# A change to a kernel

A Trainium2 kernel in raw Bass. Each change is traced through the code before it is run; then its result is given, and at the end why.

## The inputs

From the reference program:

~~~python
D_MODEL = 2048
BATCH = 1
SEQ = 256
DEPTH = 1
DEC_BATCH = 1
DEC_SEQ = 32
PAST_LEN = 256
CHUNK = 64
NORM_EPS = 1e-6
H_A = 16
HD_A = 64
D_A = H_A * HD_A
W_LORA = 64
A_LORA = 64
G_LORA = 160
LNX_EPS = 64e-5
A_COLS = 3 * D_A + W_LORA + A_LORA + G_LORA
H_B = 8
N_KV_B = 2
G_B = H_B // N_KV_B
HD_B = 128
D_B = H_B * HD_B
H_I = 16
D_I = 64
TOPK_MAX = 256
Q_BLOCK = 128
REL_BUCKETS = 32
REL_MAX_DIST = 128
N_MEM = 256
H_M = 4
HD_M = 256
D_M = H_M * HD_M
N_BRANCH = 3
IN_SIZES = (A_COLS, D_B, N_KV_B * HD_B, N_KV_B * HD_B, H_I * D_I, D_I, H_I, D_M, N_BRANCH * D_MODEL)
D_IN = sum(IN_SIZES)
N_GROUPS = 4
EXPERTS_PER_GROUP = 4
N_EXPERTS = N_GROUPS * EXPERTS_PER_GROUP
TOP_K_INNER = 2
D_EXPERT = 512
kernel_name = 'hybrid_rwkv7_dsa_memxattn_hmoe_stream_step'
~~~

The reference program's inputs, by name, type and shape:

~~~text
x_prompt: float32 [1, 256, 2048]
x_sample: float32 [1, 32, 2048]
cache_dsa_k: float32 [1, 1, 256, 2, 128]
cache_dsa_v: float32 [1, 1, 256, 2, 128]
cache_idx_k: float32 [1, 1, 256, 64]
state_rwkv_shift: float32 [1, 1, 1, 3360]
state_rwkv_wkv: float32 [1, 1, 16, 64, 64]
cache_mem_k: float32 [1, 1, 256, 4, 256]
cache_mem_v: float32 [1, 1, 256, 4, 256]
mem_prompt: float32 [1, 256, 2048]
rel_bias: float32 [32, 8]
g_attn: float32 [1, 2048]
w_in: float32 [1, 2048, 13168]
rwkv_mu: float32 [1, 3360]
rwkv_w0: float32 [1, 1024]
rwkv_w_dec: float32 [1, 64, 1024]
rwkv_a0: float32 [1, 1024]
rwkv_w_a: float32 [1, 64, 1024]
rwkv_w_g: float32 [1, 160, 1024]
rwkv_k_k: float32 [1, 1024]
rwkv_k_a: float32 [1, 1024]
rwkv_r_k: float32 [1, 16, 64]
rwkv_lnx_w: float32 [1, 1024]
rwkv_lnx_b: float32 [1, 1024]
g_mem: float32 [1, 2048]
w_mem_kv: float32 [1, 2048, 2048]
p_a: float32 [1, 1024, 2048]
p_b: float32 [1, 1024, 2048]
p_m: float32 [1, 1024, 2048]
w_o: float32 [1, 2048, 2048]
g_ffn: float32 [1, 2048]
w_grp: float32 [1, 2048, 4]
b_grp: float32 [1, 4]
w_rt: float32 [1, 2048, 16]
b_rt: float32 [1, 16]
w1: float32 [1, 16, 2048, 512]
w3: float32 [1, 16, 2048, 512]
w2: float32 [1, 16, 512, 2048]
g_final: float32 [2048]
~~~

## The kernel

This version passes the check below. Parts that the changes do not touch are left out, as marked.

~~~python
import concourse.bass as bass
from concourse import mybir
from contextlib import ExitStack
F32 = mybir.dt.float32
ALU = mybir.AluOpType
ACT = mybir.ActivationFunctionType
AX = mybir.AxisListType
P = 128
D = 2048
KC = D // P
TP, TS = 256, 32
T = TP + TS
HD_A = 64
D_A = 1024
A_COLS = 3 * D_A + 64 + 64 + 160
H_HEADS = D_A // HD_A
PAIRS = D_A // P
CH = 64
NCH = TP // CH + 1
TPAD = NCH * CH
H_B, HD_B, N_KV = 8, 128, 2
H_I, D_I = 16, 64
H_M, HD_M = 4, 256
PAST = 256
LS = PAST + TS
N_MEM = 256
EXPERTS, D_E = 16, 512
LOGITS = 4 + EXPERTS
SLOTS = 64
EPS = 1e-6
LNX_EPS = 64e-5
DECAY = 0.6065306597126334
NEG = -1.0e30
TAKEN = -3.0e38
C_Q = A_COLS
C_IK = C_Q + 1024 + 512 + 1024
C_MQ = C_IK + 80
C_G = C_MQ + 1024
Z_R, Z_K, Z_V, Z_LORA, Z_GL = 0, 8, 16, 24, 25
Z_Q, Z_KB, Z_VB, Z_IQ, Z_IK, Z_MQ = 27, 35, 37, 39, 47, 48
NZ = 56
TOK = ((0, 128), (128, 128), (256, 32))
RING = 4
STRIP = 256
K_ID, K_BLK, K_ONE, K_M2, K_ID64, K_M1T, K_LV = 0, 128, 256, 384, 512, 576, 640
K_TRI, K_IOTA, K_SEL2 = 1024, 1152, 1216
NCONST = 1344
BW = 640
E_W = 512
VEC_IN = (("g_attn", 16), ("g_mem", 16), ("g_ffn", 16), ("g_final", 16), ("rwkv_mu", 27),
          ("rwkv_w0", 8), ("rwkv_a0", 8), ("rwkv_k_k", 8), ("rwkv_k_a", 8), ("rwkv_r_k", 8),
          ("rwkv_lnx_w", 8), ("rwkv_lnx_b", 8), ("state_rwkv_shift", 27), ("b_grp", 4), ("b_rt", 16), ("w4", 4))
N_VEC_IN = sum(n for _, n in VEC_IN)
def constants():
# ... lines 55 to 81 left out
    w4 = np.tile(np.array([4, 3, 2, 1], np.float32), (P, 1))
    return c, b, w4, vis
def build(nc, a, o):
    ctx = ExitStack()
    with ctx:
        def sb(name, n):
            return ctx.enter_context(nc.sbuf_tensor(name, [P, n], F32))
        def cut(t, at, *shape):
            n = 1
            for x in shape:
                n *= x
            v = t[:, at:at + n]
            if len(shape) == 2:
                v = v.rearrange("p (a b) -> p a b", a=shape[0])
            if len(shape) == 3:
                v = v.rearrange("p (a b c) -> p a b c", a=shape[0], b=shape[1])
            return v
        def sem(name):
            return ctx.enter_context(nc.semaphore(name))
        uT_t = sb("uT", KC * T)
        Z_t = sb("Z", NZ * T)
        ring = [sb(f"ring{s}", KC * STRIP) for s in range(RING)]
        CON = sb("CON", NCONST)
        VEC = sb("VEC", 512)
        SC = sb("SC", 11840)
        uT = cut(uT_t, 0, KC, T)
        Z = cut(Z_t, 0, NZ, T)
        rslot = [cut(ring[s], 0, KC, STRIP) for s in range(RING)]
        ident = CON[:, K_ID:K_ID + P]
        blk = CON[:, K_BLK:K_BLK + P]
        ones = CON[:, K_ONE:K_ONE + P]
        id64 = CON[:, K_ID64:K_ID64 + CH]
        bank = [ctx.enter_context(nc.psum_tensor(f"bank{b}", [P, 512], F32)) for b in range(8)]
# ... lines 115 to 123 left out
        X = [cut(Z_t, D * n, D) for n in range(5)]
        muT = cut(Z_t, 5 * D, KC, N_MEM)
        XROWS = (128, 128, 32, 128, 128)
# ... lines 127 to 136 left out
        E = cut(SC, 0, H_B, E_W)
        kTs = cut(SC, 4096, N_KV, LS)
        kvt = cut(SC, 4672, 3, 512)
# ... lines 140 to 143 left out
        ikw = cut(SC, 8064, 3, 80)
# ... lines 145 to 154 left out
        MX = cut(SC, 0, KC, T)
        rw = [4608]
        zz = [Z_KB * T]
        def work(*shape):
            n = 1
            for x in shape:
                n *= x
            if rw[0] + n <= 11840:
                v = cut(SC, rw[0], *shape)
                rw[0] += n
                return v
            assert zz[0] + n <= Z_MQ * T, (rw, zz, shape)
            v = cut(Z_t, zz[0], *shape)
            zz[0] += n
            return v
        Gm = work(NCH, 2, P)
        TT = work(2, NCH, CH)
        PM = work(NCH, CH)
        RA = work(NCH, 2, CH)
# ... lines 174 to 188 left out
        U = work(CH)
# ... lines 190 to 193 left out
        SF = work(2, CH)
        mgs = work(2, T)
        NK = cut(NK_t, 0, PAIRS, T)
# ... lines 197 to 199 left out
        def g0_tile(n):
            return (Z_V if n % 2 else Z_K) + n // 2
        mring = [cut(ring[s], 0, KC * STRIP) for s in range(4)] + [cut(SC, 0, 4096), cut(SC, 4096, 4096)]
        HB = cut(SC, 8192, 4, T)
# ... lines 204 to 206 left out
        sq = cut(SC, 8192 + 9 * T, 2, T)
        XR = [cut(Z_t, 0 + D * n, D) for n in range(3)]
        u2T = cut(Z_t, 3 * D, KC, T)
        GB = cut(Z_t, 3 * D + KC * T, EXPERTS, T)
        wr = cut(Z_t, 15360, KC, LOGITS)
        RT = cut(Z_t, 15680, 384)
        lgt = cut(RT, 0, 3, LOGITS)
        YO = cut(Z_t, 0, 3, D)
        hT = uT
        u2k = cut(Z_t, 0, 3, D)
        XG = cut(Z_t, 3 * D + KC * T, KC, P)
        HS = [cut(Z_t, 3 * D + KC * T + KC * P + 4 * P * x, 4, P) for x in range(2)]
# ... lines 219 to 221 left out
        GP = cut(SC, 8192 + 9 * T, T)
        sel = cut(SC, 8192 + 10 * T, 3, P)
        selg = cut(SC, 8192 + 10 * T + 3 * P, 3, P)
        AS, RK, CNT = cut(RT, 256, 3, EXPERTS), cut(RT, 304, 3, EXPERTS), RT[:, 352:352 + EXPERTS]
        gate_t = cut(RT, 208, 3, EXPERTS)
        flag = ctx.enter_context(nc.sbuf_tensor("flag", [P, 1], mybir.dt.int32))
        dram_bias = nc.dram_tensor("bias_rows", (H_B, P, BW), F32, kind="Internal").ap()
        dram_gate = nc.dram_tensor("gate_rows", (EXPERTS, T), F32, kind="Internal").ap()
        S = {}
        def s(name):
            if name not in S:
                S[name] = sem(name)
            return S[name]
        full = [s(f"ring_full{x}") for x in range(RING)]
        mfull = [s(f"moe_full{x}") for x in range(6)]
        ENGINES = 4
        N_TR = 32 + 16
        def few_tokens(eng):
            eng.wait_ge(s("flag_done"), 1)
            return eng.value_load(flag[0:1, 0:1], min_val=0, max_val=T)
        def prime(eng, *names):
            for name in names:
                eng.sem_inc(s(name), 1)
        def primed(n):
            return n + 1
        def settle(eng):
            eng.sem_inc(s("settled"), 1)
        def phase_end(eng, k):
            eng.drain()
            eng.sem_inc(s(f"phase{k}_done"), 1)
        def phase_wait(eng, k):
            eng.wait_ge(s(f"phase{k}_done"), ENGINES)
        N_MEMS, N_MQ, N_QI = 8, 4, 10
        R_MQ = N_MEMS
        R_Q = R_MQ + N_MQ
        R_ODD = R_Q + N_QI
        R_A = R_ODD + 2
        R_PAIR = R_A + 12
        R_PA = R_PAIR + 4 * PAIRS
        R_WO = R_PA + 4
        R_END = R_WO + 8
        N_Z = 2 * (R_A - R_MQ)
        A_TILES = 24
        N_Q_MEM = 3 * len(TOK) * H_M
        assert N_Q_MEM + len(TOK) * (4 + 2 * H_B) == 4 * A_TILES
        def ends(quarter):
            return [quarter // 4] if quarter % 4 == 3 else []
        def mem_ends(n):
            return ends(3 * n - 1) if n else [], ends(3 * n), ends(3 * n + 1)
        UNITS = ((0, "gb", 0), (1, "pb", 0), (0, "gb", 1), (1, "pb", 1), (2, "gm", 0), (1, "pm", 0),
                 (2, "gm", 1), (1, "pm", 1), (3, "ga", 0), (3, "ga", 1))
        MG_LAST = (3, 8, 7, 10)
        GATES = [sum(k[0] == "g" for _, k, _ in UNITS[:u + 1]) for u in range(10)]
        PRODS = [u + 1 - g for u, g in enumerate(GATES)]
        w_in = a["w_in"][0]
# ... lines 277 to 279 left out
        def _(sp):
            def load(dst, src, name):
                return sp.dma_start(dst, src).then_inc(s(name), 16)
# ... lines 283 to 286 left out
            def freed(n):
                if n < R_MQ:
                    return s("mkv_mm"), 2 * (n + 1)
                if n < R_PAIR:
                    return s("z_mm"), 2 * (n - R_MQ + 1)
                if n < R_PA:
                    j, q = divmod(n - R_PAIR, 4)
                    return s("mg_mm"), 10 * j + MG_LAST[q]
                if n < R_WO:
                    return s("pa_mm"), 4 * (n - R_PA + 1)
                return s("wo_mm"), 2 * (n - R_WO + 1)
            def strip(n, src):
                sl = n % RING
                if n >= RING:
                    sp.wait_ge(*freed(n - RING))
                for d_, s_ in src(sl):
                    sp.dma_start(d_, s_).then_inc(full[sl], 16)
            def halves(w, col):
                v = kview(w)
                return lambda sl: [(rslot[sl][:, 8 * h:8 * h + 8, :], v[:, 8 * h:8 * h + 8, bass.ds(col, STRIP)])
                                   for h in range(2)]
            for n in range(N_MEMS):
                strip(n, halves(a["w_mem_kv"][0], n * STRIP))
            sp.wait_ge(s("xT_done"), 1)
            load(mks[:, :, :], a["cache_mem_k"][0, 0].rearrange("(t p) h d -> p t (h d)", p=P), "mks_in")
            load(mvs[:, :, :], a["cache_mem_v"][0, 0].rearrange("(t p) h d -> p t (h d)", p=P), "mvs_in")
            sp.wait_ge(s("mkv_done"), primed(16))
            for n, name in ((0, "mem_k"), (1, "mem_v")):
                sp.dma_start(o[name].rearrange("(t p) n -> p t n", p=P),
                             mkv[:, :, D_A * n:D_A * (n + 1)]).then_inc(s("out_mem"), 16)
            for q in range(4):
                strip(R_MQ + q, halves(w_in, C_MQ + q * STRIP))
            for q in range(N_QI):
                strip(R_Q + q, halves(w_in, C_Q + q * STRIP))
            strip(R_ODD, halves(w_in, 12 * STRIP))
# ... lines 322 to 324 left out
            with sp.Fori(0, 3) as it:
                for q in range(4):
                    sp.wait_ge(s("z_mm"), 8 * it + 2 * (R_A - RING + q - R_MQ + 1))
                    settle(sp)
                    for d_, s_ in halves(w_in, (4 * it + q) * STRIP)(q):
                        sp.dma_start(d_, s_).then_inc(full[q], 16)
            def merge_strips(j, q):
                if q != 1:
                    return halves(w_in, j * STRIP + (C_G + {0: 1, 2: 2, 3: 0}[q] * D))
                return lambda sl: [(rslot[sl][:, 8 * h:8 * h + 8, :], kview(a[w][0])[:, :, bass.ds(j * STRIP, STRIP)])
                                   for h, w in enumerate(("p_b", "p_m"))]
# ... lines 336 to 355 left out
            def half(w, e, h):
                if w == "w2":
                    return 4, v2[:, :, bass.ds(e, 1), 1024 * h:1024 * h + 1024].rearrange("p c e n -> p c (e n)")
                return KC, {"w1": v1, "w3": v3}[w][:, :, bass.ds(e, 1), h * STRIP:h * STRIP + STRIP].rearrange("p c e n -> p c (e n)")
            def fill(q, w, e, h):
                c, src = half(w, e, h)
                sp.dma_start(mring[q].rearrange("p (c n) -> p c n", c=c), src).then_inc(mfull[q], 16)
            UP = (("w1", 0), ("w3", 0), ("w1", 1), ("w3", 1))
# ... lines 364 to 370 left out
                    def after(name, n):
                        if not isinstance(n, int) or n > 0:
                            sp.wait_ge(s(name), n)
                            settle(sp)
# ... lines 375 to 402 left out
                        sp.wait_ge(s("o_mm"), 16 * e - (8 if h == 0 else 0))
                        settle(sp)
                        fill(4 + h, "w2", e, h)
            sp.wait_ge(s("y_done"), 3)
            sp.dma_start(o["y_p"].rearrange("(t p) n -> p t n", p=P), YO[:, 0:2, :]).then_inc(s("out_y"), 16)
            sp.dma_start(o["y_s"], YO[0:TS, 2, :]).then_inc(s("out_y"), 16)
            sp.wait_ge(s("out_mem"), 32)
            sp.wait_ge(s("out_kv"), 112)
            sp.wait_ge(s("out_wkv"), 32 * PAIRS)
            sp.wait_ge(s("out_y"), 32)
        @block.gpsimd
        def _(pool):
            prime(pool, "so_free")
# ... lines 416 to 419 left out
            def pload(dst, src, name):
                return pool.dma_start(dst, src).then_inc(s(name), 16)
# ... lines 422 to 433 left out
            for h in range(H_B):
                src = bass.AP(tensor=dram_bias.tensor, offset=h * P * BW + 128, ap=[[BW - 1, P], [1, E_W]])
                pload(E[:, h, :], src, "E_in")
            pool.wait_ge(s("kvt_done"), 3)
            for n, (k_, v_) in enumerate((("dsa_k_p", "dsa_v_p"), ("dsa_k_s", "dsa_v_s"))):
                for kv, name in ((0, k_), (1, v_)):
                    if n == 0:
                        pool.dma_start(o[name].rearrange("(t p) d -> p t d", p=P),
                                     kvt[:, 0:2, 256 * kv:256 * kv + 256]).then_inc(s("out_kv"), 16)
                    else:
                        pool.dma_start(o[name], kvt[0:TS, 2, 256 * kv:256 * kv + 256]).then_inc(s("out_kv"), 16)
            pool.dma_start(o["idx_k_p"].rearrange("(t p) d -> p t d", p=P), ikw[:, 0:2, 0:64]).then_inc(s("out_kv"), 16)
            pool.dma_start(o["idx_k_s"], ikw[0:TS, 2, 0:64]).then_inc(s("out_kv"), 16)
            pool.wait_ge(s("mix_done"), 27)
            pool.dma_start(o["shift"], vec["last"]).then_inc(s("out_kv"), 16)
# ... lines 449 to 456 left out
            def pair_in(j):
                cs = bass.ds(j * P, P)
                if not isinstance(j, int):
                    pool.wait_ge(s("rw_lora"), j)
                pool.dma_start(lst[0:64, 0, :], a["rwkv_w_dec"][0][:, cs]).then_inc(s("rw_stage"), 16)
                pool.dma_start(lst[64:128, 0, :], a["rwkv_w_a"][0][:, cs]).then_inc(s("rw_stage"), 16)
                pool.dma_start(lst[:, 1, :], a["rwkv_w_g"][0][0:128, cs]).then_inc(s("rw_stage"), 16)
                pool.dma_start(lst[0:32, 2, :], a["rwkv_w_g"][0][128:160, cs]).then_inc(s("rw_stage"), 16)
                if not isinstance(j, int):
                    pool.wait_ge(s("rw_sini"), j)
                pool.dma_start(SIst, a["state_rwkv_wkv"][0, 0].rearrange("h v k -> (h v) k")[cs, :]).then_inc(s("rw_stage"), 16)
            def pair_out(j):
                pool.wait_ge(s("rw_so"), j + 1)
                for n, name in ((0, "wkv_p"), (1, "wkv_s")):
                    pool.dma_start(o[name][bass.ds(j * P, P), :], SOb[:, n, :]).then_inc(s("out_wkv"), 16)
                pool.wait_ge(s("out_wkv"), 32 * j + 32)
                pool.sem_inc(s("so_free"), 1)
# ... lines 474 to 483 left out
            with pool.Else():
                pool.wait_ge(s("gT_done"), 1)
                pool.dma_start(dram_gate, sq[0:EXPERTS, 0, :]).then_inc(s("gate_out"), 16)
                pool.wait_ge(s("gate_out"), 16)
                pool.dma_start(GB[:, :, :], dram_gate.rearrange("e t -> (e t)").partition_broadcast(P)).then_inc(s("GB_in"), 16)
        N_VEC = 1
        def full_count(lap):
            return 32 * (lap + 1)
        @block.tensor
        def _(pe):
            mm = nc.tensor.matmul
            pe.wait_ge(s("con_in"), 16)
            def transposes(n0, srcs, count, done):
                for c in range(KC):
                    b = 4 + c % 4
                    if n0 + c >= 4:
                        pe.wait_ge(s("tr_evac"), n0 + c - 3)
                    at = 0
                    for n in srcs:
                        r = XROWS[n]
                        ins = nc.tensor.transpose(bank[b][:, at:at + r], X[n][0:r, c * P:(c + 1) * P], ident[0:r, 0:r])
                        at += r
                    ins.then_inc(s("tr_mm"), 1)
            pe.wait_ge(s("x_scaled"), 5)
            transposes(0, (0, 1, 2), T, None)
            transposes(16, (3, 4), N_MEM, None)
            pe.wait_ge(s("tr_evac"), 32)
            with pe.Fori(0, 2) as it:
# ... lines 512 to 531 left out
            def project(wait_full, q, n_tiles, tile_no, widths=(P, P), rhs=uT, evac="z_evac", mmdone="z_mm", base=0):
                pe.wait_ge(full[q], wait_full)
                for t in range(n_tiles):
                    if not isinstance(tile_no, int) or tile_no + t >= 2:
                        pe.wait_ge(s(evac), tile_no + t - 1)
                    w = widths[t]
                    for c in range(KC):
                        ins = mm(bank[t][0:w, 0:T], rslot[q][:, c, sum(widths[:t]):sum(widths[:t]) + w], rhs[:, c, :],
                                 start=c == 0, stop=c == KC - 1)
                    ins.then_inc(s(mmdone), 1)
# ... lines 542 to 548 left out
            def a_mms(n):
                for _ in range(n):
                    i, k = todo_a.pop(0)
                    g, t = R_A + i // 2, i % 2
                    if k == 0:
                        if t == 0:
                            pe.wait_ge(full[g % 4], full_count(g // 4))
                        pe.wait_ge(s("z_evac"), N_Z + i - 1)
                    for c in range(4 * k, 4 * k + 4):
                        ins = mm(bank[t][:, 0:T], rslot[g % 4][:, c, P * t:P * t + P], uT[:, c, :], start=c == 0, stop=c == KC - 1)
                    if k == 3:
                        ins.then_inc(s("z_mm"), 1)
# ... lines 561 to 585 left out
            phase_end(pe, 3)
            phase_wait(pe, 3)
            for tt, (t0, tn) in enumerate(TOK):
                if tt:
                    pe.wait_ge(s("kvt_done"), tt)
                for k in range(4):
                    ins = nc.tensor.transpose(bank[2][0:tn, 128 * k:128 * k + 128], Z[:, Z_KB + k, t0:t0 + tn], ident)
                nc.tensor.transpose(bank[3][0:tn, 0:80], Z[0:80, Z_IK, t0:t0 + tn], ident[0:80, 0:80]).then_inc(s("kvt_mm"), 1)
            pe.wait_ge(s("past_in"), 112)
            pe.wait_ge(s("kvt_done"), 3)
            for half in range(2):
                ins = mm(bank[4][64 * half:64 * half + 64, 0:T], id64[0:64, :], Z[0:64, Z_IK, :], start=True, stop=True)
# ... lines 598 to 607 left out
            for tt, (t0, tn) in enumerate(TOK):
                L = TP if tt < 2 else LS
# ... lines 610 to 663 left out
                def merge_mms(n):
                    for _ in range(n):
                        four_mms(*todo.pop(0))
# ... lines 667 to 681 left out
                def unit_waits(u, q):
                    pe.wait_ge(full[q], 32 * j + full_count(R_PAIR // 4))
                    if u < 2:
                        pe.wait_ge(s("mg_exp"), primed(6 * j))
                    elif UNITS[u - 2][1][0] == "g":
                        pe.wait_ge(s("mg_exp"), primed(6 * j + GATES[u - 2]))
                    else:
                        pe.wait_ge(s("mg_prod"), primed(4 * j + PRODS[u - 2]))
# ... lines 690 to 803 left out
                        for c in range(KC):
                            ins = mm(bank[t][:, 0:T], rslot[q][:, c, P * t:P * t + P], MX[:, c, :], start=c == 0, stop=c == KC - 1)
                        ins.then_inc(s("wo_mm"), 1)
            pe.wait_ge(s("xr_in"), 48)
            for c in range(KC):
                if c >= 2:
                    pe.wait_ge(s("res_evac"), c - 1)
                for n, (t0, tn) in enumerate(TOK):
                    ins = nc.tensor.transpose(bank[2 + c % 2][:, t0:t0 + tn], XR[n][0:tn, P * c:P * c + P], ident[0:tn, 0:tn])
                ins.then_inc(s("res_mm"), 1)
            phase_end(pe, 6)
            def sum_squares(n0):
                for c in range(KC):
                    pe.wait_ge(s("sq"), n0 + c + 1)
                    ins = mm(bank[2][:, 0:T], ones, sq[:, c % 2, :], start=c == 0, stop=c == KC - 1)
                    ins.then_inc(s("sq_mm"), 1)
            phase_wait(pe, 6)
            sum_squares(0)
            pe.wait_ge(s("u2_done"), KC)
            pe.wait_ge(s("wr_in"), 16)
            for tt, (t0, tn) in enumerate(TOK):
                for c in range(KC):
                    ins = mm(bank[3][0:tn, 32 * tt:32 * tt + LOGITS], u2T[:, c, t0:t0 + tn], wr[:, c, :], start=c == 0, stop=c == KC - 1)
            ins.then_inc(s("rt_mm"), 1)
            n = 0
            for tt, (t0, tn) in enumerate(TOK):
                for c4 in range(4):
                    b = 4 + n % 2
                    if n >= 2:
                        pe.wait_ge(s("u2k_evac"), n - 1)
                    for c in range(4):
                        ins = nc.tensor.transpose(bank[b][0:tn, P * c:P * c + P], u2T[:, 4 * c4 + c, t0:t0 + tn], ident)
                    ins.then_inc(s("u2k_mm"), 1)
                    n += 1
            pe.wait_ge(s("gate_done"), 1)
            tri = CON[:, K_TRI:K_TRI + P]
            for tt, (t0, tn) in enumerate(TOK):
# ... lines 841 to 845 left out
            ins.then_inc(s("rank_mm"), 1)
            pe.wait_ge(s("u2k_evac"), 12)
            few = few_tokens(pe)
            with pe.If(few < SLOTS + 1):
                with pe.Fori(0, EXPERTS // 2) as i:
# ... lines 851 to 854 left out
                    for c4 in range(4):
                        if c4 >= 2:
                            pe.wait_ge(s("xg_evac"), 4 * i + c4 - 1)
                        for c in range(4):
                            for tt, (t0, tn) in enumerate(TOK):
# ... lines 860 to 919 left out
                        for f in range(4):
                            ins = mm(bank[b][:, 0:T], wv[:, f, P * (m_ % 8):P * (m_ % 8) + P], HB[:, f, :], start=f == 0, stop=f == 3)
                        ins.then_inc(s("o_mm"), 1)
            sum_squares(KC)
            n = 0
            for tt, (t0, tn) in enumerate(TOK):
                for c4 in range(4):
                    b = 4 + n % 4
                    pe.wait_ge(s("yT_done"), 4 * c4 + 4)
                    if n >= 4:
                        pe.wait_ge(s("tr_evac"), N_TR + n - 3)
# ... lines 931 to 935 left out
        def _(act):
            A = nc.scalar.activation
# ... lines 938 to 957 left out
            with act.Fori(0, 2) as it:
                for q in range(4):
                    for t in range(2):
                        act.wait_ge(s("mkv_mm"), 8 * it + 2 * q + t + 1)
                        A(mkv[:, t, bass.ds((4 * it + q) * STRIP, STRIP)], bank[t][:, 0:STRIP], ACT.Copy).then_inc(s("mkv_done"), 1)
            for n in range(16):
                act.wait_ge(s("tr_mm"), 32 + n + 1)
                A(mkT[:, n // 8, n % 8, :], bank[4 + n % 4][:, 0:N_MEM], ACT.Copy).then_inc(s("tr_evac"), 1)
            phase_end(act, 1)
            phase_wait(act, 1)
# ... lines 968 to 989 left out
            def a_evac(i):
                act.wait_ge(s("z_mm"), N_Z + i + 1)
                act.wait_ge(s("mix_done"), i + 2)
                A(zraw[:, 1 - i % 2, :], bank[i % 2][:, 0:T], ACT.Copy).then_inc(s("z_evac"), 1)
# ... lines 994 to 1023 left out
            for tt, (t0, tn) in enumerate(TOK):
                L = TP if tt < 2 else LS
# ... lines 1026 to 1058 left out
            with act.Fori(0, PAIRS) as j:
                def gate(u):
                    _, kind, t = UNITS[u]
                    act.wait_ge(s("mg_mm"), 10 * j + u + 1)
                    if kind == "ga":
                        dst = Z[:, bass.ds(j + (Z_V if t else Z_K), 1), :].rearrange("p a t -> p (a t)")
                    else:
                        dst = mgs[:, t, :]
                        act.wait_ge(s("mg_prod"), primed(4 * j + (0 if kind == "gb" else 1 + t)))
                    A(dst, bank[u % 2][:, 0:T], ACT.Tanh, scale=0.5).then_inc(s("mg_exp"), 1)
# ... lines 1069 to 1071 left out
                A(lw[:, 1, 0:T], bank[7][:, 0:T], ACT.Tanh, scale=0.5, bias=vec["ha0"][:, bass.ds(j, 1)])
                A(gg, bank[5][:, 0:T], ACT.Copy).then_inc(s("rw_lact"), 1)
                act.wait_ge(s("rw_cum"), j + 1)
                exv = ex.rearrange("p a (c t) -> p a c t", c=NCH)
# ... lines 1076 to 1079 left out
                act.drain()
                A(vec["ee"], exv[:, 0, :, CH - 1:CH].rearrange("p c t -> p (c t)"), ACT.Copy).then_inc(s("rw_exp"), 1)
                gate(0)
                act.wait_ge(s("rw_gram"), j + 1)
                A(tokm[:, 0:8, :], bank[6][:, :].rearrange("p (c t) -> p c t", c=8), ACT.Copy)
                A(tokm[:, 8:15, :], bank[7][:, 0:448].rearrange("p (c t) -> p c t", c=7), ACT.Copy).then_inc(s("rw_tok"), 1)
                for u in (2, 4, 6, 8):
                    gate(u)
                act.wait_ge(s("rw_mean"), j + 1)
                act.wait_ge(s("so_free"), primed(j))
                A(SOb, bank[6][:, 0:P].rearrange("p (n k) -> p n k", n=2), ACT.Copy).then_inc(s("rw_so"), 1)
                act.wait_ge(s("rw_var"), j + 1)
                A(t2, bank[3][:, 0:T], ACT.Sqrt, scale=1.0 / HD_A, bias=vec["eps"][:, 0:1]).then_inc(s("rw_std"), 1)
# ... lines 1093 to 1095 left out
            with act.Fori(0, 2) as it:
                for q in range(8):
                    act.wait_ge(s("wo_mm"), 8 * it + q + 1)
                    A(hT[:, bass.ds(8 * it + q, 1), :].rearrange("p a t -> p (a t)"), bank[q % 2][:, 0:T], ACT.Copy, scale=0.5).then_inc(s("wo_evac"), 1)
            phase_end(act, 6)
            for c in range(KC):
                act.wait_ge(s("res_evac"), c + 1)
                if c >= 2:
                    act.wait_ge(s("sq_mm"), c - 1)
                A(sq[:, c % 2, :], hT[:, c, :], ACT.Square).then_inc(s("sq"), 1)
            act.wait_ge(s("mean_sq"), 2)
            A(rstd, rstd, ACT.Sqrt).then_inc(s("root"), 1)
            act.wait_ge(s("rt_a"), 1)
            A(cut(RT, 64, 3, 4), cut(RT, 64, 3, 4), ACT.Exp)
            A(cut(RT, 80, 3, 1), cut(RT, 80, 3, 1), ACT.Exp).then_inc(s("rt_b"), 1)
            n = 0
            for tt, (t0, tn) in enumerate(TOK):
                for c4 in range(4):
                    act.wait_ge(s("u2k_mm"), n + 1)
                    A(u2k[0:tn, tt, 512 * c4:512 * c4 + 512], bank[4 + n % 2][0:tn, :], ACT.Copy).then_inc(s("u2k_evac"), 1)
                    n += 1
            few = few_tokens(act)
            with act.If(few < SLOTS + 1):
                with act.Fori(0, EXPERTS // 2) as i:
                    act.wait_ge(s("gp_mm"), i + 1)
                    A(GP, bank[3][:, 0:T], ACT.Copy).then_inc(s("gp_evac"), 1)
                    for c4 in range(4):
                        act.wait_ge(s("xg_mm"), 4 * i + c4 + 1)
                        A(XG[:, 4 * c4:4 * c4 + 4, :], bank[c4 % 2][:, :].rearrange("p (a b) -> p a b", a=4), ACT.Copy).then_inc(s("xg_evac"), 1)
                    for x in range(2):
                        act.wait_ge(s("hp_mm"), 4 * i + 2 * x + 2)
                        act.wait_ge(s("hs_done"), 2 * i + x) if x else act.wait_ge(s("sc_add"), primed(16 * i))
                        A(sgx, bank[2 + x][:, 0:256], ACT.Sigmoid).then_inc(s("sgx_done"), 1)
                    for g in range(4):
                        if g % 2 == 0:
                            act.wait_ge(s("w2_mm"), 4 * i + 3 + g // 2)
                        A(Yk[:, 512 * g:512 * g + 512], bank[4 + g][:, :], ACT.Copy).then_inc(s("yk_evac"), 1)
            with act.Else():
                with act.Fori(0, EXPERTS) as e:
# ... lines 1135 to 1138 left out
            for c in range(KC):
                if c >= 2:
                    act.wait_ge(s("sq_mm"), KC + c - 1)
                A(sq[:, c % 2, :], hT[:, c, :], ACT.Square).then_inc(s("sq"), 1)
            act.wait_ge(s("mean_sq"), 3)
            A(rstd, rstd, ACT.Sqrt).then_inc(s("root"), 1)
            n = 0
            for tt, (t0, tn) in enumerate(TOK):
                for c4 in range(4):
                    act.wait_ge(s("tr_mm"), N_TR + n + 1)
                    A(YO[0:tn, tt, 512 * c4:512 * c4 + 512], bank[4 + n % 4][0:tn, :], ACT.Copy).then_inc(s("tr_evac"), 1)
                    n += 1
                act.drain()
                act.sem_inc(s("y_done"), 1)
        @block.vector
        def _(dve):
            V = nc.vector
# ... lines 1156 to 1164 left out
            for n in range(5):
                r = XROWS[n]
                V.tensor_scalar(X[n][0:r, :], X[n][0:r, :], vec["rs"][0:r, n:n + 1], None, ALU.mult).then_inc(s("x_scaled"), 1)
            phase_end(dve, 1)
            phase_wait(dve, 1)
            dve.wait_ge(s("vec_in"), 16 * N_VEC)
            lastv = vec["last"].rearrange("p (a b) -> p a b", a=2)
            def one(ap, i):
                return ap[:, i:i + 1] if isinstance(i, int) else ap[:, bass.ds(i, 1)]
# ... lines 1174 to 1190 left out
            n0 = 2 * (R_ODD - R_MQ)
            dve.wait_ge(s("z_evac"), n0 + 1)
            mix(0, 24)
            dr()
            dve.wait_ge(s("z_evac"), n0 + 2)
            mix(1, 25)
            dr()
            dve.wait_ge(s("z_evac"), n0 + 3)
            mix(0, 26, 32)
            phase_end(dve, 2)
            phase_wait(dve, 2)
            def a_mix(i):
                dr()
                dve.wait_ge(s("z_evac"), N_Z + i + 1)
                mix(1 - i % 2, i)
            n = 0
            for tt, (t0, tn) in enumerate(TOK):
                for h in range(H_M):
                    dve.wait_ge(s("ma_log"), n + 1)
                    V.reduce_max(vec["nmax"][0:tn, 1:2], bank[2][0:tn, 0:N_MEM], AX.X)
                    dr()
                    V.tensor_scalar(vec["nmax"][0:tn, 0:1], vec["nmax"][0:tn, 1:2], -HD_M ** -0.5, None, ALU.mult).then_inc(s("ma_max"), 1)
                    dve.wait_ge(s("ma_exp"), n + 1)
                    V.reciprocal(vec["rsum"][0:tn, 0:1], vec["sum"][0:tn, 0:1])
                    dr()
                    V.tensor_scalar(prob[0:tn, 0:N_MEM], prob[0:tn, 0:N_MEM], vec["rsum"][0:tn, 0:1], None, ALU.mult).then_inc(s("ma_prob"), 1)
                    for tiles in mem_ends(n):
                        for i in tiles:
# ... lines 1219 to 1223 left out
            phase_wait(dve, 3)
            for tt, (t0, tn) in enumerate(TOK):
                dve.wait_ge(s("kvt_mm"), tt + 1)
                V.tensor_copy(kvt[0:tn, tt, :], bank[2][0:tn, :])
                V.tensor_copy(ikw[0:tn, tt, :], bank[3][0:tn, 0:80])
                dr()
                V.tensor_scalar(vec["iw"][0:tn, 16 * tt:16 * tt + 16], ikw[0:tn, tt, 64:80], (H_I * D_I) ** -0.5, None, ALU.mult).then_inc(s("kvt_done"), 1)
            dve.wait_ge(s("prep_mm"), 1)
            V.tensor_copy(brow[0:H_B, 0:512], bank[7][0:H_B, :])
# ... lines 1233 to 1238 left out
            for tt, (t0, tn) in enumerate(TOK):
                L = TP if tt < 2 else LS
# ... lines 1241 to 1266 left out
                for h in range(H_B):
# ... lines 1268 to 1273 left out
                    dr()
                    V.tensor_scalar(vec["nmax"][0:tn, 0:1], vec["nmax"][0:tn, 1:2], -1.0, None, ALU.mult).then_inc(s("at_max"), 1)
                    dve.wait_ge(s("at_exp"), m + 1)
                    V.reciprocal(vec["rsum"][0:tn, 0:1], vec["sum"][0:tn, 0:1])
                    dr()
                    V.tensor_scalar(prob[0:tn, 0:L], prob[0:tn, 0:L], vec["rsum"][0:tn, 0:1], None, ALU.mult).then_inc(s("at_prob"), 1)
                    a_tile = (N_Q_MEM + tt * (4 + 2 * H_B)) // 4
                    if h == 0:
# ... lines 1282 to 1307 left out
            def bc(ap, n):
                return ap.unsqueeze(1).to_broadcast([P, n, ap.shape[-1]])
            with dve.Fori(0, PAIRS) as j:
                def pv(name):
                    return vec[name][:, bass.ds(j, 1)]
                def zt(t0):
                    return Z[:, bass.ds(j + t0, 1), :].rearrange("p a t -> p (a t)")
# ... lines 1315 to 1352 left out
                def hat(dst, dsts, x, e, neg=False):
                    xv = x[:, 0:TP].rearrange("p (c t) -> p c t", c=4)
                    if neg:
                        V.scalar_tensor_tensor(dst, xv, -1.0, exv[:, e, 0:4, :], ALU.mult, ALU.mult)
                        V.scalar_tensor_tensor(dsts, x[:, TP:T], -1.0, exv[:, e, 4, 0:TS], ALU.mult, ALU.mult)
                    else:
                        V.tensor_tensor(dst, xv, exv[:, e, 0:4, :], ALU.mult)
                        V.tensor_tensor(dsts, x[:, TP:T], exv[:, e, 4, 0:TS], ALU.mult)
# ... lines 1361 to 1453 left out
            phase_end(dve, 5)
            phase_wait(dve, 5)
            dve.wait_ge(s("wo_evac"), primed(KC))
            for c in range(KC):
                dve.wait_ge(s("res_mm"), c + 1)
                V.tensor_tensor(hT[:, c, :], hT[:, c, :], bank[2 + c % 2][:, 0:T], ALU.add).then_inc(s("res_evac"), 1)
            phase_end(dve, 6)
            phase_wait(dve, 6)
            dve.wait_ge(s("sq_mm"), KC)
            V.tensor_scalar(rstd, bank[2][:, 0:T], 1.0 / D, EPS, ALU.mult, ALU.add).then_inc(s("mean_sq"), 1)
            dve.wait_ge(s("root"), 2)
            V.reciprocal(rstd, rstd)
            dr()
            for c in range(KC):
                V.scalar_tensor_tensor(u2T[:, c, :], hT[:, c, :], vec["g_ffn"][:, c:c + 1], rstd, ALU.mult, ALU.mult).then_inc(s("u2_done"), 1)
            V.memset(lgt[:, :, :], 0.0)
            dr()
            dve.wait_ge(s("rt_mm"), 1)
            b3 = bank[3][:, 0:96].rearrange("p (t n) -> p t n", t=3)
            bias = VEC[:, N_VEC_IN - 24:N_VEC_IN - 4]
            V.tensor_tensor(lgt[:, 0:2, :], b3[:, 0:2, 0:LOGITS], bc(bias, 2), ALU.add)
            V.tensor_tensor(lgt[0:TS, 2, :], b3[0:TS, 2, 0:LOGITS], bias[0:TS, :], ALU.add)
# ... lines 1476 to 1480 left out
            def first_max(onehot_, vals, mx):
                V.reduce_max(mx.rearrange("p t a -> p (t a)"), vals, AX.X)
                dr()
                V.tensor_tensor(tmp4, vals, mx.to_broadcast([P, 3, 4]), ALU.is_equal)
                dr()
                V.tensor_tensor(tmp4, tmp4, w4, ALU.mult)
                dr()
                V.reduce_max(wa.rearrange("p t a -> p (t a)"), tmp4, AX.X)
                dr()
                V.tensor_tensor(onehot_, tmp4, wa.to_broadcast([P, 3, 4]), ALU.is_equal)
                dr()
# ... lines 1492 to 1528 left out
                                oh1[:, t, :].unsqueeze(1).to_broadcast([P, 4, 4]), ALU.mult)
            dr()
            dve.sem_inc(s("gate_done"), 1)
            dve.wait_ge(s("rank_mm"), 1)
            for tt, (t0, tn) in enumerate(TOK):
                V.tensor_copy(RK[0:tn, tt, :], bank[6][0:tn, 16 * tt:16 * tt + 16])
            V.reduce_max(CNT[:, 0:1], bank[6][:, 48:64], AX.X)
# ... lines 1536 to 1538 left out
            with dve.If(few < SLOTS + 1):
                def select(i):
                    for x in range(2):
                        def col(ap):
                            return ap[:, 2 * i + x:2 * i + x + 1] if isinstance(i, int) else ap[:, bass.ds(2 * i + x, 1)]
                        for tt, (t0, tn) in enumerate(TOK):
                            for dst, by in ((sel, AS), (selg, gate_t)):
                                V.tensor_scalar(dst[0:tn, tt, SLOTS * x:SLOTS * x + SLOTS], CON[0:tn, K_IOTA:K_IOTA + SLOTS],
                                                col(RK[0:tn, tt, :]), col(by[0:tn, tt, :]), ALU.is_equal, ALU.mult)
                    dr()
                    dve.sem_inc(s("sel_done"), 1)
                def hidden(i):
                    for x in range(2):
                        dve.wait_ge(s("sgx_done"), 2 * i + x + 1)
                        V.tensor_tensor(hvx, sgx, bank[2 + x][:, 0:256], ALU.mult)
                        dr()
                        V.tensor_tensor(HS[x][:, :, SLOTS * x:SLOTS * x + SLOTS], hvx.rearrange("p (f k) -> p f k", f=4),
                                        bank[2 + x][:, 256:512].rearrange("p (f k) -> p f k", f=4), ALU.mult).then_inc(s("hs_done"), 1)
                        dr()
                def add_outputs(i):
                    for m_ in range(KC):
                        dve.wait_ge(s("sc_mm2"), 16 * i + m_ + 1)
                        V.tensor_tensor(hT[:, m_, :], hT[:, m_, :], bank[4 + m_ % 4][:, 0:T], ALU.add).then_inc(s("sc_add"), 1)
                    dr()
                for x in range(2):
                    V.memset(HS[x], 0.0)
                select(0)
                with dve.Fori(1, EXPERTS // 2) as i:
                    hidden(i - 1)
# ... lines 1568 to 1571 left out
            with dve.Else():
# ... lines 1573 to 1577 left out
                with dve.Fori(0, EXPERTS) as e:
# ... lines 1579 to 1586 left out
                    for m_ in range(KC):
                        dve.wait_ge(s("o_mm"), 16 * e + m_ + 1)
                        V.tensor_tensor(hT[:, m_, :], hT[:, m_, :], bank[4 + m_ % 4][:, 0:T], ALU.add).then_inc(s("o_done"), 1)
            dr()
            dve.sem_inc(s("acc_done"), 1)
            dve.wait_ge(s("sq_mm"), 2 * KC)
            V.tensor_scalar(rstd, bank[2][:, 0:T], 1.0 / D, EPS, ALU.mult, ALU.add).then_inc(s("mean_sq"), 1)
            dve.wait_ge(s("root"), 3)
            V.reciprocal(rstd, rstd)
            dr()
            for c in range(KC):
                V.scalar_tensor_tensor(hT[:, c, :], hT[:, c, :], vec["g_final"][:, c:c + 1], rstd, ALU.mult, ALU.mult).then_inc(s("yT_done"), 1)
OUTS = [("y_p", (TP, D)), ("y_s", (TS, D)), ("dsa_k_p", (TP, 256)), ("dsa_v_p", (TP, 256)), ("idx_k_p", (TP, 64)),
        ("shift", (P, 54)), ("wkv_p", (1024, 64)), ("mem_k", (N_MEM, 1024)), ("mem_v", (N_MEM, 1024)),
        ("dsa_k_s", (TS, 256)), ("dsa_v_s", (TS, 256)), ("idx_k_s", (TS, 64)),
        ("wkv_s", (1024, 64))]
COMPARE = True
def kernel(**inputs):
# ... lines 1605 to 1625 left out
    a = {k[3:]: nc.dram_tensor(k, v.shape, F32, kind="ExternalInput").ap() for k, v in arrays.items()}
    o = {k: nc.dram_tensor(f"out_{k}", shape, F32, kind="ExternalOutput").ap() for k, shape in OUTS}
# ... lines 1628 to 1638 left out
~~~

## The check

Each version is built for the chip and then run in the instruction-level simulator with its race detector on. The run must end, and the outputs must be finite and agree with the reference within bounds. A version can fail by a data race, a semaphore race, a deadlock, NaN or inf, wrong values, a read of memory that it has not written, or a refusal by the build. The simulator fills memory that was never written with NaN and refuses most reads of bytes that still belong to an earlier tile. The race detector takes semaphore waits and drains, with what follows from them, as order. Queue order serves between TensorE's matmuls and transposes, except in the row-tile case below; on another engine it does not order a compute instruction's write after an earlier compute instruction's read, whatever the distance. It also counts as data races, when nothing orders them, two engines on one PSUM bank and 32-partition quadrant, reads included; two matmuls from different row tiles of one tiling mode into one bank and quadrant; and two Pool instructions in which different Q7 cores both read or both write the same 16 partitions, the cores being counted from each operand's start partition. A wait on an engine's compute instruction covers its earlier compute instructions. Most reads of SBUF or PSUM bytes last written under another tensor's name are refused, padding included.

## Change 1, to the kernel above

~~~diff
--- before.py
+++ after.py
@@ -211,6 +211,7 @@
         wr = cut(Z_t, 15360, KC, LOGITS)
         RT = cut(Z_t, 15680, 384)
         lgt = cut(RT, 0, 3, LOGITS)
+        lgT = cut(SC, 8192, T)[0:LOGITS, :]
         YO = cut(Z_t, 0, 3, D)
         hT = uT
         u2k = cut(Z_t, 0, 3, D)
@@ -310,12 +311,12 @@
             sp.wait_ge(s("xT_done"), 1)
             load(mks[:, :, :], a["cache_mem_k"][0, 0].rearrange("(t p) h d -> p t (h d)", p=P), "mks_in")
             load(mvs[:, :, :], a["cache_mem_v"][0, 0].rearrange("(t p) h d -> p t (h d)", p=P), "mvs_in")
+            for q in range(4):
+                strip(R_MQ + q, halves(w_in, C_MQ + q * STRIP))
             sp.wait_ge(s("mkv_done"), primed(16))
             for n, name in ((0, "mem_k"), (1, "mem_v")):
                 sp.dma_start(o[name].rearrange("(t p) n -> p t n", p=P),
                              mkv[:, :, D_A * n:D_A * (n + 1)]).then_inc(s("out_mem"), 16)
-            for q in range(4):
-                strip(R_MQ + q, halves(w_in, C_MQ + q * STRIP))
             for q in range(N_QI):
                 strip(R_Q + q, halves(w_in, C_Q + q * STRIP))
             strip(R_ODD, halves(w_in, 12 * STRIP))
@@ -403,13 +404,15 @@
                         sp.wait_ge(s("o_mm"), 16 * e - (8 if h == 0 else 0))
                         settle(sp)
                         fill(4 + h, "w2", e, h)
+            for t in range(2):
+                sp.wait_ge(s("y_done"), t + 1)
+                sp.dma_start(o["y_p"][P * t:P * t + P, :], YO[:, t, :]).then_inc(s("out_y"), 16)
             sp.wait_ge(s("y_done"), 3)
-            sp.dma_start(o["y_p"].rearrange("(t p) n -> p t n", p=P), YO[:, 0:2, :]).then_inc(s("out_y"), 16)
             sp.dma_start(o["y_s"], YO[0:TS, 2, :]).then_inc(s("out_y"), 16)
             sp.wait_ge(s("out_mem"), 32)
             sp.wait_ge(s("out_kv"), 112)
             sp.wait_ge(s("out_wkv"), 32 * PAIRS)
-            sp.wait_ge(s("out_y"), 32)
+            sp.wait_ge(s("out_y"), 48)
         @block.gpsimd
         def _(pool):
             prime(pool, "so_free")
@@ -504,8 +507,9 @@
                         ins = nc.tensor.transpose(bank[b][:, at:at + r], X[n][0:r, c * P:(c + 1) * P], ident[0:r, 0:r])
                         at += r
                     ins.then_inc(s("tr_mm"), 1)
+            pe.wait_ge(s("x_scaled"), 3)
+            transposes(0, (0, 1, 2), T, None)
             pe.wait_ge(s("x_scaled"), 5)
-            transposes(0, (0, 1, 2), T, None)
             transposes(16, (3, 4), N_MEM, None)
             pe.wait_ge(s("tr_evac"), 32)
             with pe.Fori(0, 2) as it:
@@ -586,11 +590,9 @@
             phase_end(pe, 3)
             phase_wait(pe, 3)
             for tt, (t0, tn) in enumerate(TOK):
-                if tt:
-                    pe.wait_ge(s("kvt_done"), tt)
                 for k in range(4):
-                    ins = nc.tensor.transpose(bank[2][0:tn, 128 * k:128 * k + 128], Z[:, Z_KB + k, t0:t0 + tn], ident)
-                nc.tensor.transpose(bank[3][0:tn, 0:80], Z[0:80, Z_IK, t0:t0 + tn], ident[0:80, 0:80]).then_inc(s("kvt_mm"), 1)
+                    ins = nc.tensor.transpose(bank[2 + 2 * tt][0:tn, 128 * k:128 * k + 128], Z[:, Z_KB + k, t0:t0 + tn], ident)
+                nc.tensor.transpose(bank[3 + 2 * tt][0:tn, 0:80], Z[0:80, Z_IK, t0:t0 + tn], ident[0:80, 0:80]).then_inc(s("kvt_mm"), 1)
             pe.wait_ge(s("past_in"), 112)
             pe.wait_ge(s("kvt_done"), 3)
             for half in range(2):
@@ -804,37 +806,42 @@
                         for c in range(KC):
                             ins = mm(bank[t][:, 0:T], rslot[q][:, c, P * t:P * t + P], MX[:, c, :], start=c == 0, stop=c == KC - 1)
                         ins.then_inc(s("wo_mm"), 1)
+            phase_end(pe, 6)
             pe.wait_ge(s("xr_in"), 48)
+            def square_sum(c, n0=0):
+                pe.wait_ge(s("sq"), n0 + c + 1)
+                mm(bank[2][:, 0:T], ones, sq[:, c % 2, :], start=c == 0, stop=c == KC - 1).then_inc(s("sq_mm"), 1)
             for c in range(KC):
                 if c >= 2:
                     pe.wait_ge(s("res_evac"), c - 1)
                 for n, (t0, tn) in enumerate(TOK):
-                    ins = nc.tensor.transpose(bank[2 + c % 2][:, t0:t0 + tn], XR[n][0:tn, P * c:P * c + P], ident[0:tn, 0:tn])
+                    ins = nc.tensor.transpose(bank[4 + c % 2][:, t0:t0 + tn], XR[n][0:tn, P * c:P * c + P], ident[0:tn, 0:tn])
                 ins.then_inc(s("res_mm"), 1)
-            phase_end(pe, 6)
-            def sum_squares(n0):
-                for c in range(KC):
-                    pe.wait_ge(s("sq"), n0 + c + 1)
-                    ins = mm(bank[2][:, 0:T], ones, sq[:, c % 2, :], start=c == 0, stop=c == KC - 1)
-                    ins.then_inc(s("sq_mm"), 1)
+                if c >= 2:
+                    square_sum(c - 2)
+            for c in range(KC - 2, KC):
+                square_sum(c)
             phase_wait(pe, 6)
-            sum_squares(0)
-            pe.wait_ge(s("u2_done"), KC)
             pe.wait_ge(s("wr_in"), 16)
+            n = 0
+            for c in range(KC):
+                pe.wait_ge(s("u2_done"), c + 1)
+                ins = mm(bank[3][0:LOGITS, 0:T], wr[:, c, :], u2T[:, c, :], start=c == 0, stop=c == KC - 1)
+                if c == KC - 1:
+                    ins.then_inc(s("rt_mm"), 1)
+                if c % 4 == 3:
+                    for tt, (t0, tn) in enumerate(TOK):
+                        b = 4 + n % 2
+                        if n >= 2:
+                            pe.wait_ge(s("u2k_evac"), n - 1)
+                        for d in range(c - 3, c + 1):
+                            ins = nc.tensor.transpose(bank[b][0:tn, P * (d % 4):P * (d % 4) + P], u2T[:, d, t0:t0 + tn], ident)
+                        ins.then_inc(s("u2k_mm"), 1)
+                        n += 1
+            pe.wait_ge(s("u2_done"), KC + 1)
             for tt, (t0, tn) in enumerate(TOK):
-                for c in range(KC):
-                    ins = mm(bank[3][0:tn, 32 * tt:32 * tt + LOGITS], u2T[:, c, t0:t0 + tn], wr[:, c, :], start=c == 0, stop=c == KC - 1)
+                ins = nc.tensor.transpose(bank[7][0:tn, 32 * tt:32 * tt + LOGITS], lgT[:, t0:t0 + tn], ident[0:LOGITS, 0:LOGITS])
             ins.then_inc(s("rt_mm"), 1)
-            n = 0
-            for tt, (t0, tn) in enumerate(TOK):
-                for c4 in range(4):
-                    b = 4 + n % 2
-                    if n >= 2:
-                        pe.wait_ge(s("u2k_evac"), n - 1)
-                    for c in range(4):
-                        ins = nc.tensor.transpose(bank[b][0:tn, P * c:P * c + P], u2T[:, 4 * c4 + c, t0:t0 + tn], ident)
-                    ins.then_inc(s("u2k_mm"), 1)
-                    n += 1
             pe.wait_ge(s("gate_done"), 1)
             tri = CON[:, K_TRI:K_TRI + P]
             for tt, (t0, tn) in enumerate(TOK):
@@ -920,7 +927,8 @@
                         for f in range(4):
                             ins = mm(bank[b][:, 0:T], wv[:, f, P * (m_ % 8):P * (m_ % 8) + P], HB[:, f, :], start=f == 0, stop=f == 3)
                         ins.then_inc(s("o_mm"), 1)
-            sum_squares(KC)
+            for c in range(KC):
+                square_sum(c, KC)
             n = 0
             for tt, (t0, tn) in enumerate(TOK):
                 for c4 in range(4):
@@ -1105,15 +1113,15 @@
                 A(sq[:, c % 2, :], hT[:, c, :], ACT.Square).then_inc(s("sq"), 1)
             act.wait_ge(s("mean_sq"), 2)
             A(rstd, rstd, ACT.Sqrt).then_inc(s("root"), 1)
+            n = 0
+            for c4 in range(4):
+                for tt, (t0, tn) in enumerate(TOK):
+                    act.wait_ge(s("u2k_mm"), n + 1)
+                    A(u2k[0:tn, tt, 512 * c4:512 * c4 + 512], bank[4 + n % 2][0:tn, :], ACT.Copy).then_inc(s("u2k_evac"), 1)
+                    n += 1
             act.wait_ge(s("rt_a"), 1)
             A(cut(RT, 64, 3, 4), cut(RT, 64, 3, 4), ACT.Exp)
             A(cut(RT, 80, 3, 1), cut(RT, 80, 3, 1), ACT.Exp).then_inc(s("rt_b"), 1)
-            n = 0
-            for tt, (t0, tn) in enumerate(TOK):
-                for c4 in range(4):
-                    act.wait_ge(s("u2k_mm"), n + 1)
-                    A(u2k[0:tn, tt, 512 * c4:512 * c4 + 512], bank[4 + n % 2][0:tn, :], ACT.Copy).then_inc(s("u2k_evac"), 1)
-                    n += 1
             few = few_tokens(act)
             with act.If(few < SLOTS + 1):
                 with act.Fori(0, EXPERTS // 2) as i:
@@ -1224,8 +1232,8 @@
             phase_wait(dve, 3)
             for tt, (t0, tn) in enumerate(TOK):
                 dve.wait_ge(s("kvt_mm"), tt + 1)
-                V.tensor_copy(kvt[0:tn, tt, :], bank[2][0:tn, :])
-                V.tensor_copy(ikw[0:tn, tt, :], bank[3][0:tn, 0:80])
+                V.tensor_copy(kvt[0:tn, tt, :], bank[2 + 2 * tt][0:tn, :])
+                V.tensor_copy(ikw[0:tn, tt, :], bank[3 + 2 * tt][0:tn, 0:80])
                 dr()
                 V.tensor_scalar(vec["iw"][0:tn, 16 * tt:16 * tt + 16], ikw[0:tn, tt, 64:80], (H_I * D_I) ** -0.5, None, ALU.mult).then_inc(s("kvt_done"), 1)
             dve.wait_ge(s("prep_mm"), 1)
@@ -1454,10 +1462,10 @@
             phase_end(dve, 5)
             phase_wait(dve, 5)
             dve.wait_ge(s("wo_evac"), primed(KC))
+            phase_end(dve, 6)
             for c in range(KC):
                 dve.wait_ge(s("res_mm"), c + 1)
-                V.tensor_tensor(hT[:, c, :], hT[:, c, :], bank[2 + c % 2][:, 0:T], ALU.add).then_inc(s("res_evac"), 1)
-            phase_end(dve, 6)
+                V.tensor_tensor(hT[:, c, :], hT[:, c, :], bank[4 + c % 2][:, 0:T], ALU.add).then_inc(s("res_evac"), 1)
             phase_wait(dve, 6)
             dve.wait_ge(s("sq_mm"), KC)
             V.tensor_scalar(rstd, bank[2][:, 0:T], 1.0 / D, EPS, ALU.mult, ALU.add).then_inc(s("mean_sq"), 1)
@@ -1469,7 +1477,9 @@
             V.memset(lgt[:, :, :], 0.0)
             dr()
             dve.wait_ge(s("rt_mm"), 1)
-            b3 = bank[3][:, 0:96].rearrange("p (t n) -> p t n", t=3)
+            V.tensor_copy(lgT, bank[3][0:LOGITS, 0:T]).then_inc(s("u2_done"), 1)
+            dve.wait_ge(s("rt_mm"), 2)
+            b3 = bank[7][:, 0:96].rearrange("p (t n) -> p t n", t=3)
             bias = VEC[:, N_VEC_IN - 24:N_VEC_IN - 4]
             V.tensor_tensor(lgt[:, 0:2, :], b3[:, 0:2, 0:LOGITS], bc(bias, 2), ALU.add)
             V.tensor_tensor(lgt[0:TS, 2, :], b3[0:TS, 2, 0:LOGITS], bias[0:TS, :], ALU.add)
@@ -1529,6 +1539,9 @@
                                 oh1[:, t, :].unsqueeze(1).to_broadcast([P, 4, 4]), ALU.mult)
             dr()
             dve.sem_inc(s("gate_done"), 1)
+            for x in range(2):
+                V.memset(HS[x], 0.0)
+            dr()
             dve.wait_ge(s("rank_mm"), 1)
             for tt, (t0, tn) in enumerate(TOK):
                 V.tensor_copy(RK[0:tn, tt, :], bank[6][0:tn, 16 * tt:16 * tt + 16])
@@ -1560,8 +1573,6 @@
                         dve.wait_ge(s("sc_mm2"), 16 * i + m_ + 1)
                         V.tensor_tensor(hT[:, m_, :], hT[:, m_, :], bank[4 + m_ % 4][:, 0:T], ALU.add).then_inc(s("sc_add"), 1)
                     dr()
-                for x in range(2):
-                    V.memset(HS[x], 0.0)
                 select(0)
                 with dve.Fori(1, EXPERTS // 2) as i:
                     hidden(i - 1)
~~~

### Trace

1. The hunks in order.
- `lgT` names SC columns 8192..8479, partitions 0..19.
- SP: the four `R_MQ` strips move ahead of the `mkv_done` wait and the `out_mem` stores.
- SP tail: `y_p` is stored in two DMAs on `y_done` 1 and 2; `out_y` goes to 48.
- PE start: the first transposes wait for `x_scaled` 3 instead of 5.
- PE phase 4: the kv transposes use banks 2/3, 4/5, 6/7, and the `kvt_done` wait goes. DVE reads the same banks.
- PE/DVE phase 6: `phase_end` moves before the residual adds, the residual uses banks 4/5, and `square_sum` is interleaved.
- Router: logits are formed transposed in bank 3, copied to `lgT`, and transposed back in bank 7. `u2k` runs c4-major.
- The ACT `u2k` copies move before `rt_a`. The `HS` memsets move before the branch.

2. `lgT` storage. `HB` starts at SC 8192, `sq` at 8192+2592=10784, and `mring[5]` ends at 8192, so expert fills miss `lgT`. The RWKV work area covered it, but DVE has passed `phase_wait(dve, 5)`. Should an unseen name such as `rstd` overlap, the DVE readers in `u2_done` precede a `dr()` before the copy. Closed.

3. Strips. n=8 waits on `freed(4)`: `mkv_mm` >= 10; n=11 waits on `freed(7)`: 16. These counts say PE has finished the strip in that slot. They need PE, whose bank reuse needs ACT's evacuation, and neither needs SP's stores. Strip 12 waits for `z_mm` 2, as before. Could an early fill satisfy a PE wait for lap 2 of `ring_full`? The lap-3 increments follow the lap-2 matmuls through `mkv_mm`, so no. Could `mkv` be overwritten before its store? Its layout is left out; the store's issue never ordered its completion, and the moved strips write only ring slots.

4. Output stores. ACT runs `act.drain()` then `y_done` +1 per token tile, so count 1 covers YO[:,0], 2 covers YO[:,1], 3 covers YO[0:32,2]. Rows `P*t:P*t+P` equal the old `(t p)` layout. Three DMAs of 16 give 48. ACT writing tile 1 while tile 0 is stored touches disjoint columns.

5. `x_scaled`. DVE scales n=0..4 in order, one increment each; count 3 means X[0..2] are written. The transposes read only those three, and `wait_ge(s("x_scaled"), 5)` precedes tiles 3 and 4. DVE's remaining writes are to other columns of Z_t. `muT` starts at 5*D=10240, where X[4] ends. Closed.

6. kv banks. tt=0: 2/3, tt=1: 4/5, tt=2: 6/7. While DVE reads 2/3, PE may write 4/5: different banks. Earlier users of 4..7 are behind `phase_wait(pe, 3)`. The next PE write, bank 4 in the `half` loop, follows `kvt_done` 3, and that increment comes after all copies and a `dr()`. Bank 7's later use falls under the same wait. DVE's indices match.

7. Phase 6 barrier. What did it protect? PE's drain now follows the last `wo` matmul, so the ring slots and MX (SC 0..4607) are free for expert fills; XR is in Z_t 0..6143, outside the rings. DVE's end now follows `wo_evac` primed(16) with a drain. Lines of the phase-6 loads are partly left out; nothing printed overwrites XR or `hT` after phase 6 without a further wait. No cycle arises: each `phase_end` now needs less than before.

8. Interleave by hand. c=0,1: transposes into banks 4,5. c=2: wait `res_evac` 1, transposes into 4, then `square_sum(0)` waits `sq` 1, from ACT after `res_evac` 1. ACT c=2 waits `sq_mm` 1, already supplied. Middle c=8: `res_evac` 7, then `square_sum(6)` needs `sq` 7; ACT's seventh square needs `res_evac` 7 and `sq_mm` 5. The tail runs 14 and 15 after DVE's last adds, needing no later PE work. No deadlock. The accumulation sits alone in bank 2; transposes go to 4/5, so no transpose clears its bits. DVE reads bank 2 only at `sq_mm` 16. Slot reuse in `sq` follows `sq_mm` c-1, the matmul c-2. Does the early bank 2 write meet an old reader? The old residual wrote bank 2 at this same place, before the barrier too. Whether the phase-5 wait on PE also covers 4/5 lies in left-out lines; a barrier there would cover all banks, and ACT's bank 5 read `gg` belongs to the phase-5 loop.

9. Router shapes. lhsT `wr[:, c, :]` is [128,20], rhs [128,288], output [20,288] fp32, 1152 bytes in bank 3. `u2_done` c+1 guards each c. At c=3 the first `u2k` transpose goes to bank 4: have DVE's residual reads of 4/5 ended? `u2_done` 4 follows them all on DVE. n>=2 waits `u2k_evac` n-1, the evacuation of n-2; ACT's loop is likewise c4-major, so n matches. `d % 4` gives the four columns. The logits' group in bank 3 is not disturbed by 4/5.

10. Return transpose. `rt_mm` 1 comes with the c=15 matmul; DVE copies bank 3 into `lgT`, raising `u2_done` from 16 to 17; PE waits `KC + 1`. Only that copy can supply 17. Input [20,tn] with a 20x20 identity gives [tn,20] at bank 7 column 32*tt. DVE waits `rt_mm` 2, raised on the last of three in-order transposes, and reads rows 0..127 for two tiles and 0..31 for the third: all written.

11. Cycle over `rt_a`? Had ACT waited `rt_a` first, PE would stick on `u2k_evac`; but ACT now copies all twelve first, and those need only PE and `u2_done`. So PE reaches the bank 7 transposes and DVE proceeds. `u2k` (Z_t 0..6143) overwrites XR only after `u2k_mm`, which covers PE's earlier XR reads. Bank 3 and 7 reuse follows `gate_done`.

12. `HS` memset. `HS` spans Z_t 12800..13823; `GB` spans 10752..15359, so the Else path shares bytes. `gate_done` is raised before the memset; could Else fill `GB` meanwhile? The printed branch entries of PE and ACT go through `few_tokens`, waiting `flag_done`, and the count feeding `flag` is reduced by DVE after the memsets and their `dr()`. `GB` follows `gT_done` inside that branch. `wr` at 15360 is untouched. Previous owners of these bytes ended with phase 5. In the If path the zeros still precede `hidden`.

13. Weighing: no race, cycle or layout fault survives. The riskiest new access is the bank 7 round trip through `lgT`, closed by `wait_ge(s("u2_done"), KC + 1)` and `wait_ge(s("rt_mm"), 2)`; next is the `HS` memset against `GB`, closed by the `flag_done` chain. The remaining doubt lies in the left-out phase-6 loads. The forecast is that the version passes.

Verdict before the run: it passes the check (chance of passing: 83 in 100).

### Result

The version passed the check.

## Why change 1 passed

A near version deadlocked:

~~~text
DeadlockException: Deadlock detected!
simulate(): machine quiescent with 55 timeline(s) still parked — deadlock:
  core 0 I-328: parked on SemWait { wait: SyncWait { sync_type: semaphore, id: 128, ant_name: Some("flag_done"), wait_mode: sem_ge_imm, wait_value: Some(1), wait_reg: None }, receive_overhead_ns: 0 }
  core 0 I-3458: parked on SemWait { wait: SyncWait { sync_type: semaphore, id: 215, ant_name: Some("u2k_evac"), wait_mode: sem_ge_imm, wait_value: Some(1), wait_reg: None }, receive_overhead_ns: 29 }
  core 0 I-5412: parked on SemWait { wait: SyncWait { sync_type: semaphore, id: 249, ant_name: Some("rt_a"), wait_mode: sem_ge_imm, wait_value: S
~~~

From that version to this one:

~~~diff
--- before.py
+++ after.py
@@ -1114,7 +1114,4 @@
             act.wait_ge(s("mean_sq"), 2)
             A(rstd, rstd, ACT.Sqrt).then_inc(s("root"), 1)
-            act.wait_ge(s("rt_a"), 1)
-            A(cut(RT, 64, 3, 4), cut(RT, 64, 3, 4), ACT.Exp)
-            A(cut(RT, 80, 3, 1), cut(RT, 80, 3, 1), ACT.Exp).then_inc(s("rt_b"), 1)
             n = 0
             for c4 in range(4):
@@ -1123,4 +1120,7 @@
                     A(u2k[0:tn, tt, 512 * c4:512 * c4 + 512], bank[4 + n % 2][0:tn, :], ACT.Copy).then_inc(s("u2k_evac"), 1)
                     n += 1
+            act.wait_ge(s("rt_a"), 1)
+            A(cut(RT, 64, 3, 4), cut(RT, 64, 3, 4), ACT.Exp)
+            A(cut(RT, 80, 3, 1), cut(RT, 80, 3, 1), ACT.Exp).then_inc(s("rt_b"), 1)
             few = few_tokens(act)
             with act.If(few < SLOTS + 1):
~~~

The break could most easily come at the router. PE now interleaves the `u2k` transposes with the logit matmuls, so `rt_mm` first rises at `c == KC - 1`. By then nine transpose groups lie ahead of it in PE's order. From `n = 2` each group waits for `u2k_evac` n-1, which only ACT's copies supply.

ACT's order keeps this right: all twelve copies stand before `act.wait_ge(s("rt_a"), 1)`. They need only PE's transposes, which need only `wr_in`, `u2_done` and ACT's own earlier copies. PE then reaches both `rt_mm` increments and DVE gets its logits.

The near version put the `rt_a` wait first. I-3458 is parked on `u2k_evac` at 1, which is PE's wait at `n = 2`, the third group after `c = 3`. I-5412 is parked on `rt_a`, ACT's wait. DVE's `rt_a` increment is in left-out lines. It likely follows the logits, so DVE likely stands at `rt_mm`, although the cut message does not show that. I-328 on `flag_done` is likely only downstream.

The original kernel also had `rt_a` before the copies. It was safe there because PE issued every logit matmul and raised `rt_mm` before the first `u2k` transpose. The rule comes from the code: an engine's waits run in its program order, so these waits must not form a cycle.

On a chip. No chip run of this version is shown, and a pass in the simulator leaves that open.

The trace in hindsight. The forecast was right. Step 11 decided it: "Had ACT waited `rt_a` first, PE would stick on `u2k_evac`" is what the near version's message shows, with PE's wait at value 1. The pass settles, for the simulator and on the paths that ran, the doubts in step 7 about the phase-6 loads and in step 8 about banks 4/5 after phase 5. Both rested on left-out lines, as did the `mkv` layout in step 3, the names of overlapping buffers in step 2 and the `flag` write in step 12. The `rt_a` increment assumed in step 11 is also unprinted.

To carry over. When one engine's work is interleaved so that a result is signalled only after steps that need another engine's evacuations, check that the evacuating engine does not wait for something derived from that result before it evacuates.
